# A change to a kernel

A Trainium2 kernel in raw Bass. Each change is traced through the code before it is run; then its result is given, and at the end why.

## The inputs

From the reference program:

~~~python
D_MODEL = 1024
BATCH = 1
SEQ = 2048
DEPTH = 2
DEC_BATCH = 1
DEC_SEQ = 64
PAST_LEN = 2048
CHUNK = 64
HEAD_DIM = 64
QBLK = 128
BRANCH_W = D_MODEL // 2
H_A = BRANCH_W // HEAD_DIM
A_BACK_CHUNKS = 8
A_WINDOW = A_BACK_CHUNKS * CHUNK
A_REL_CLIP = 128
H_B = BRANCH_W // HEAD_DIM
FORGET_BIAS_INIT = 4.0
H_C = BRANCH_W // HEAD_DIM
KV_C = max(1, H_C // 4)
C_WINDOW = 128
C_BACK_CHUNKS = C_WINDOW // CHUNK
H_D = BRANCH_W // HEAD_DIM
H_IDX = 4
D_IDX = 64
TOPK_MAX = 256
NUM_BUCKETS = 32
T5_MAX_DISTANCE = 128
NORM_EPS = 1e-6
NEG_INF = -1e30
N_AB = DEPTH - DEPTH // 2
N_CD = DEPTH // 2
D_A = H_A * HEAD_DIM
D_B = H_B * HEAD_DIM
D_C = H_C * HEAD_DIM
D_D = H_D * HEAD_DIM
D_MIX = D_A + D_B
AB_SIZES = (D_A, D_A, D_A, D_A, D_B, D_B, D_B, D_B, H_B)
CD_SIZES = (D_C, KV_C * HEAD_DIM, KV_C * HEAD_DIM, D_C, D_D, HEAD_DIM, HEAD_DIM, H_IDX * D_IDX, D_IDX, H_IDX, D_D)
P_AB = sum(AB_SIZES)
P_CD = sum(CD_SIZES)
kernel_name = 'hybrid_chunk_stream_encoder_step'
~~~

The reference program's inputs, by name, type and shape:

~~~text
x_prompt: float32 [1, 2048, 1024]
x_sample: float32 [1, 64, 1024]
cache_a_k: float32 [1, 1, 512, 8, 64]
cache_a_v: float32 [1, 1, 512, 8, 64]
cache_b_k: float32 [1, 1, 2048, 8, 64]
cache_b_v: float32 [1, 1, 2048, 8, 64]
cache_b_logf: float32 [1, 1, 2048, 8]
cache_c_k: float32 [1, 1, 128, 2, 64]
cache_c_v: float32 [1, 1, 128, 2, 64]
cache_d_k: float32 [1, 1, 2048, 64]
cache_d_v: float32 [1, 1, 2048, 64]
cache_d_idx: float32 [1, 1, 2048, 64]
norm_g: float32 [2, 1024]
w_in_ab: float32 [1, 1024, 4104]
b_forget: float32 [1, 8]
a_rel_table: float32 [1, 257, 8]
w_out_ab: float32 [1, 1024, 1024]
w_in_cd: float32 [1, 1024, 2756]
sinks_c: float32 [1, 8]
w_out_cd: float32 [1, 1024, 1024]
t5_table: float32 [32, 16]
final_g: float32 [1024]
~~~

## The kernel

This version passes the check below. Parts that the changes do not touch are left out, as marked.

~~~python
import numpy as np
import concourse.bass as bass
from concourse import mybir
from contextlib import ExitStack
F32 = mybir.dt.float32
BF16 = mybir.dt.bfloat16
F32R = mybir.dt.float32r
I32 = mybir.dt.int32
ALU = mybir.AluOpType
ACT = mybir.ActivationFunctionType
AX = mybir.AxisListType
P = 128
D = 1024
KT = D // P
SEQ = 2048
NB = SEQ // P + 1
LAST = NB - 1
OWN = 64
ROWS = NB * P
HD = 64
PAIR = 2 * HD
HALF = D // 2
BANK = 512
CHUNK_TILES = BANK // P
TOPK = 256
NIDX = 4
RC = -(-ROWS // BANK)
TW = 448
TUNITS = HALF // P * RC
VW_W = 2 * HD + HD + NIDX
KC_U, KD_U, QI_U = 0, RC, 2 * RC
QG2_UNITS = 2 * TUNITS + 2 * NB
NEG = -1e30
LOWEST = -3.0e38
EPS = 1e-6
FIRST_SEL = 2
N_SIGN = 6
SEL_BLOCKS = [*range(FIRST_SEL + 1, NB - N_SIGN + 1), FIRST_SEL, *range(NB - N_SIGN + 1, NB)]
# ... lines 39 to 49 left out
def rows_of(ap):
    return ap.rearrange("(b p) c -> p b c", p=P)
class Ctx:
    pass
def allocate(nc, stack, prefix):
    sems = []
    def give_back():
        nc.clear_and_free_semaphores(sems)
# ... lines 58 to 63 left out
    def sem(name):
        sems.append(nc.alloc_semaphore(f"{prefix}_{name}"))
        return sems[-1]
    return sb, ps, sem
class BiasTiles:
    def __init__(self, nc, d, sb, ps, sem):
# ... lines 70 to 83 left out
        self.loaded, self.lines, self.rel, self.stored, self.flipped, self.kept, self.out = (sem(n) for n in (
# ... lines 85 to 89 left out
    def load(self, sp):
        d = self.d
        sp.dma_start(self.rev[:], d.a_rev).then_inc(self.loaded, 16)
        sp.dma_start(self.t5[:], d.t5_t).then_inc(self.loaded, 16)
        sp.dma_start(self.mask[:], d.mask_a).then_inc(self.loaded, 16)
        sp.dma_start(self.flip[:], d.flip).then_inc(self.loaded, 16)
    def move(self, sp):
        d, (LA, LT) = self.d, self.lengths
        sp.wait_ge(self.lines, 2 + len(d.t5_runs))
        sp.dma_start(d.line_a, self.line_a).then_inc(self.stored, 16)
        sp.dma_start(d.line_t, self.line_t[:]).then_inc(self.stored, 16)
        sp.wait_ge(self.rel, 1)
        sp.dma_start(d.line_d, self.line_d).then_inc(self.stored, 16)
        sp.wait_ge(self.stored, 48)
# ... lines 104 to 112 left out
    def reverse(self, pe, n):
        k, h, c0, c1 = self.pieces[n]
        if n == 0:
            pe.wait_ge(self.loaded, 64)
# ... lines 117 to 122 left out
    def draw(self, dve):
        nc, H, line_t, t5 = self.nc, self.H, self.line_t, self.t5
        dve.wait_ge(self.loaded, 64)
# ... lines 126 to 132 left out
    def keep(self, dve, n):
        k, h, c0, c1 = self.pieces[n]
        dve.wait_ge(self.flipped, n + 1)
        dst, src = self.tile[k][:, h, c0:c1], self.bank[n % 4][:, 0:c1 - c0]
        by_tile = lambda ap: ap.rearrange("p (t c) -> p t c", c=P)
        if k == 0:
            self.nc.vector.tensor_tensor(dst, src, self.mask[:, c0:c1], ALU.add).then_inc(self.kept, 1)
# ... lines 140 to 142 left out
        else:
            self.nc.vector.tensor_copy(dst, src).then_inc(self.kept, 1)
def first_norm(nc, d, h_hi, h_lo, wf, bf):
    with ExitStack() as st:
        sb, ps, sem = allocate(nc, st, "norm1")
# ... lines 148 to 163 left out
        G = KT // CHUNK_TILES
# ... lines 165 to 168 left out
        with nc.Block() as block:
# ... lines 170 to 208 left out
            def _(pool):
# ... lines 210 to 212 left out
                def leave(b):
                    pool.wait_ge(rounded, b + 1)
                    rows = slice(b * P, (b + 1) * P)
# ... lines 216 to 230 left out
            def _(pe):
                pe.wait_ge(consts, 32)
                for b in range(NB):
                    pe.wait_ge(scaled, b + 1)
                    for q in range(G):
# ... lines 236 to 238 left out
                        for k in range(CHUNK_TILES):
                            f = (q * CHUNK_TILES + k) * P
# ... lines 241 to 245 left out
            def _(dve):
# ... lines 247 to 253 left out
                for b in range(NB):
# ... lines 255 to 258 left out
                    for q in range(G):
                        u = b * G + q
                        dve.wait_ge(turned, u + 1)
                        ks = slice(q * CHUNK_TILES, (q + 1) * CHUNK_TILES)
                        nc.vector.tensor_tensor(h[b % 2][:, ks, :],
                                                pT[u % 4][:].rearrange("p (k n) -> p k n", k=CHUNK_TILES),
                                                g[:, ks].unsqueeze(2).broadcast_to([P, CHUNK_TILES, P]),
                                                ALU.mult).then_inc(kept, 1)
                    for n in pieces_behind(b):
                        tiles.keep(dve, n)
def group_units(kind):
# ... lines 270 to 277 stand in the diff
    turns = len(groups) // 2
    def load(sp):
        with sp.Fori(0, passes) as i:
# ... lines 281 to 287 stand in the diff
        with pe.Fori(0, passes) as i:
# ... lines 289 to 296 stand in the diff
                        w = min(BANK, ROWS - r * BANK)
                        last = nc.tensor.matmul(pA[s][:, 0:w], W[j % 2][:, k, c * P:(c + 1) * P],
                                                hT[:, k, r * BANK:r * BANK + w], start=(k == 0), stop=(k == KT - 1))
                    else:
                        last = nc.tensor.matmul(pA[s][:, 0:w], hT[:, k, r * P:(r + 1) * P],
                                                W[j % 2][:, k, 0:w], start=(k == 0), stop=(k == KT - 1))
                last.then_inc(mm, 1)
                if u == NU - 1 or units[u + 1][0] != j:
                    pe.wait_ge(mm, i * NU + u + 1)
                    pe.sem_inc(w_free[j % 2], 1)
    def evacuate(eng, mine, scalar):
        for s in mine:
            eng.sem_inc(ev[s], 1)
        if scalar:
            for s in range(2):
                eng.sem_inc(stored[s], 16)
        with eng.Fori(0, passes) as i:
            for u, (j, n, c, r) in enumerate(units):
                w = BANK if groups[j][0] == "T" else groups[j][1]
                s = ring.slot(u)
                if s in mine:
                    eng.wait_ge(mm, i * NU + u + 1)
                    eng.wait_ge(stored[s], ring.before(i, u) * 16 + 16)
                    if scalar:
                        nc.scalar.activation(stage[s][:, 0:w], pA[s][:, 0:w], ACT.Copy).then_inc(ev[s], 1)
                    else:
                        nc.vector.tensor_copy(stage[s][:, 0:w], pA[s][:, 0:w]).then_inc(ev[s], 1)
                if scalar:
                    eng.wait_ge(ev[s], ring.through(i, u) + 1)
                    eng.dma_start(dests[j](i, n), stage[s][:, 0:w]).then_inc(stored[s], 16)
        if scalar:
            for s in range(2):
# ... lines 329 to 335 stand in the diff
    GW = BANK // 2
    PASSES, GROUPS = 2, 4 * HALF // GW
    with ExitStack() as st:
        sb, ps, sem = allocate(nc, st, "ab")
        raw = sb("W_raw", [P, KT, GW])
        W_hi = [sb(f"W_hi{j}", [P, KT, GW], F32R) for j in range(2)]
        W_lo = [sb(f"W_lo{j}", [P, KT, GW], F32R) for j in range(2)]
# ... lines 343 to 352 left out
        raw_in, rounded, split, mm, passed_sp, passed_dve = (sem(n) for n in (
            "raw_in", "w_rounded", "w_split", "products", "passed_sp", "passed_dve"))
        nf_split, nf_out = sem("nf_split"), sem("nf_out")
        w_free = [sem(f"w_free{j}") for j in range(2)]
        ev = [sem(f"staged{s}") for s in range(2)]
        stored = [sem(f"stored{s}") for s in range(2)]
        chunks = [(c, min(BANK, ROWS - c)) for c in range(0, ROWS, BANK)]
        units = []
        for j in range(GROUPS):
            mine = [(c, r) for c in range(GW // P) for r in range(RC)] if j < GROUPS // 2 else [(0, b) for b in range(NB)]
# ... lines 363 to 365 left out
        turns = GROUPS // 2
        PREFETCH = 2
        def dest(i, j, n):
            kind, half = j // 2, j % 2
            if kind < 2:
                return (d.q1, d.k1)[kind][bass.ds(i, 1), half * (GW // P * RC) + n].rearrange("g p c -> (g p) c")
            return (d.gate1, d.v1)[kind - 2][bass.ds(i, 1), n * P:(n + 1) * P, half * GW:(half + 1) * GW
# ... lines 373 to 380 left out
        def round_group(act, i, j):
            act.wait_ge(raw_in, i * (GROUPS * 16) + j * 16 + 16)
            act.wait_ge(w_free[j % 2], i * turns + j // 2 + 1)
# ... lines 384 to 388 left out
        def evacuate(eng, mine, scalar, prepare):
            for s in mine:
                eng.sem_inc(ev[s], 1)
            if scalar:
                for s in range(2):
                    eng.sem_inc(stored[s], 16)
            prepare(eng, 0, 0)
            with eng.Fori(0, PASSES) as i:
                for u, (j, n, c, r) in enumerate(units):
                    w = TW if j < GROUPS // 2 else GW
                    s = ring.slot(u)
                    if s in mine:
                        eng.wait_ge(mm, i * NU + u + 1)
                        eng.wait_ge(stored[s], ring.before(i, u) * 16 + 16)
                        if scalar:
                            nc.scalar.activation(stage[s][:, 0:w], pA[s][:, 0:w], ACT.Copy).then_inc(ev[s], 1)
                        else:
                            nc.vector.tensor_copy(stage[s][:, 0:w], pA[s][:, 0:w]).then_inc(ev[s], 1)
                    if scalar:
                        eng.wait_ge(ev[s], ring.through(i, u) + 1)
                        eng.dma_start(dest(i, j, n), stage[s][:, 0:w]).then_inc(stored[s], 16)
                    if n == PREFETCH:
                        prepare(eng, i + (j + 1) // GROUPS, (j + 1) % GROUPS)
            if scalar:
                for s in range(2):
                    eng.wait_ge(stored[s], PASSES * ring.per_pass[s] * 16 + 16)
        with nc.Block() as block:
            @block.sync
            def _(sp):
                def load(at, i, j):
                    if not isinstance(at, int) or at > 0:
                        sp.wait_ge(split, at)
                        sp.sem_inc(passed_sp, 1)
                    src = d.w_ab[bass.ds(i * GROUPS + j, 1)].rearrange("g (k p) c -> p (g k) c", p=P)
                    sp.dma_start(raw[:], src).then_inc(raw_in, 16)
# ... lines 424 to 453 left out
            def _(pe):
                for k in range(2):
                    pe.sem_inc(w_free[k], 1)
# ... lines 457 to 465 left out
                with pe.Fori(0, PASSES) as i:
                    for u, (j, n, c, r) in enumerate(units):
# ... lines 468 to 470 left out
                        pe.wait_ge(ev[s], ring.before(i, u) + 1)
                        if j < GROUPS // 2:
                            w = min(TW, ROWS - r * TW)
                            cols, rows = slice(c * P, (c + 1) * P), slice(r * TW, r * TW + w)
# ... lines 475 to 480 left out
                        last.then_inc(mm, 1)
                        if u == NU - 1 or units[u + 1][0] != j:
                            pe.wait_ge(mm, i * NU + u + 1)
                            pe.sem_inc(w_free[j % 2], 1)
# ... lines 485 to 520 left out
HEADS = 8
GROUP = BANK // P
# ... lines 523 to 613 left out
def attention_by_keys(nc, d, caches, q_src, k_src, v_src, ck_src, cv_src, out_dst):
# ... lines 615 to 621 left out
    with ExitStack() as st:
        sb, ps, sem = allocate(nc, st, "attAB")
# ... lines 624 to 626 left out
        NST = 3
# ... lines 628 to 670 left out
        def item_loads(sp, h, n):
# ... lines 672 to 676 left out
            elif h:
                sp.wait_ge(q_split, h)
            src = (k_src, q_src, ck_src)[n](h)
            for half in (slice(0, HD), slice(HD, P)):
# ... lines 681 to 684 left out
                sp.dma_start(dst, src).then_inc(raw_in[m % 2], 16)
        def forget_loads(sp, h):
# ... lines 687 to 689 left out
            for dst, src in ((k_b[j][FORGET:AUX, 0:SEQ], d.nf[0, :, g, 0:SEQ]),
                             (k_b[j][FORGET:AUX, SEQ:ROWS], d.nf[1, :, g, SEQ:ROWS]),
                             (c_b[j][FORGET:AUX, :], d.nf[1, :, g, 0:SEQ])):
                sp.dma_start(dst.bitcast(F32), src).then_inc(forget_in[j], 16)
# ... lines 694 to 717 left out
        def split_queries(dve, h):
# ... lines 719 to 723 left out
            nc.vector.scalar_tensor_tensor(q_a[j][HD:P, :], raw[m % 2][HD:P, 0:ROWS], HD ** -0.5,
                                           q_a[j][HD:P, :].bitcast(F32), ALU.mult, ALU.subtract).then_inc(q_split, 1)
# ... lines 726 to 742 left out
        with nc.Block() as block:
            @block.sync
            def _(sp):
                sp.dma_start(ident[:], d.ident).then_inc(ident_in, 16)
                for h in range(NH):
                    if kinds[h] == "A":
                        bias_loads(sp, h)
                    for n in range(ITEMS):
                        item_loads(sp, h, n)
                        if h == 0 and n == 1:
                            for dst, src in ((identb, d.identb), (tri, d.tri), (tri_t, d.tri_t)):
                                sp.dma_start(dst[:], src).then_inc(consts, 16)
# ... lines 755 to 787 left out
            def _(pe):
# ... lines 789 to 794 left out
                def maximum(m):
# ... lines 796 to 798 left out
                    if m == 0 or plan.units[plan.maxima[m - 1][0]][0] != h:
                        pe.wait_ge(k_split, 2 * h + 1)
                        pe.wait_ge(q_split, h + 1)
# ... lines 802 to 844 left out
                def scores(c):
# ... lines 846 to 852 left out
                    for x, (t, i0, n, at) in enumerate(pieces):
                        hi, lo, ks = operands(h, blocks[0], t)
                        w = plan.wide[u]
                        cols = slice((blocks[0] + i0) * P, (blocks[0] + i0) * P + n * w)
# ... lines 857 to 919 left out
            def _(act):
                def exponent(c):
# ... lines 922 to 925 left out
                    src = p_t[c % 2] if kind_of(c) == "B" else s_t[c % NST]
                    nc.scalar.activation(pt[c % NPT][:, 0:w], src[:, 0:w], ACT.Exp).then_inc(exped, 1)
# ... lines 928 to 954 left out
            def _(dve):
                def reduce(m):
# ... lines 957 to 959 left out
                    out, src = mx[u % 2][:, i, nth:nth + 1], p_s[g % 3][:, 0:n * P]
                    h, blocks = plan.units[u]
                    if kinds[h] == "B":
                        nc.vector.tensor_reduce(out, src, AX.X, ALU.max).then_inc(s_free, 1)
# ... lines 964 to 1069 left out
class BlockPlan:
    def __init__(self, kind, n_cache):
# ... lines 1072 to 1113 left out
        turns = lambda b: range(-(-self.tiles[b] // CHUNK_TILES)) if kind == "D" else range(0)
# ... lines 1115 to 1159 left out
def attention_by_blocks(nc, d, kind, q_first, key_srcs, out_dst):
# ... lines 1161 to 1167 left out
    NRAW, NPT, NST, NMASK, NES = 4, 4, 3, 3, 8
    with ExitStack() as st:
        sb, ps, sem = allocate(nc, st, "att" + kind)
# ... lines 1171 to 1181 left out
        q_raw = [sb(f"q_raw{k}", [P, HEADS, P]) for k in range(NRAW)]
# ... lines 1183 to 1219 left out
        q_in = [sem(f"q_in{k}") for k in range(NRAW)]
# ... lines 1221 to 1227 left out
        def key_loads(sp, m):
            g, n = items[m]
            own, cached = key_srcs(g)[0:2]
            for half in (slice(0, HD), slice(HD, P)):
                if n == 1:
                    sp.dma_start(raw[m][half, :], cached).then_inc(raw_in[m], 16)
                else:
                    sp.dma_start(raw[m][half, :].rearrange("p (r c) -> p r c", c=BANK), own).then_inc(raw_in[m], 16)
        def query_loads(eng, b):
            c = plan.block[b]
            if b >= NRAW:
                eng.wait_ge(q_split, b - NRAW + 1)
                eng.wait_ge(q_copied, b - NRAW + 1)
            for half in (slice(0, HD), slice(HD, P)):
                for odd in range(2):
                    src = d.qg2[q_first:q_first + TUNITS].rearrange("(c r) p n -> r p c n", r=RC)[
                        c // CHUNK_TILES, odd * HD:(odd + 1) * HD, :, c % CHUNK_TILES * P:(c % CHUNK_TILES + 1) * P]
                    dst = q_raw[b % NRAW][half].rearrange("p (c o) n -> p c o n", o=2)[:, :, odd, :]
                    eng.dma_start(dst, src).then_inc(q_in[b % NRAW], 16)
        def mask_loads(sp, b):
# ... lines 1248 to 1253 left out
            src = d.adm2[:, (1 - c) * P:2 * P] if c < FIRST_SEL else d.select[c, :, 0:w]
            sp.dma_start(msk[b % NMASK][:, 0:w], src).then_inc(mask_in[b % NMASK], 16)
# ... lines 1256 to 1272 left out
        with nc.Block() as block:
# ... lines 1274 to 1304 left out
            def _(pool):
                own = {}
                def prepare(b):
# ... lines 1308 to 1313 left out
                    nc.gpsimd.tensor_tensor(q_a[s][HD:P], q_raw[b % NRAW][HD:P], q_a[s][HD:P].bitcast(F32), ALU.subtract
                                            ).then_inc(q_split, 1)
                    pool.wait_ge(q_split, b + 1)
# ... lines 1317 to 1367 left out
            def _(pe):
# ... lines 1369 to 1392 left out
                def fill(f):
# ... lines 1394 to 1396 left out
                    if f == plan.fills_of[u][0]:
                        pe.wait_ge(q_split, b + 1)
# ... lines 1399 to 1503 left out
            def _(act):
# ... lines 1505 to 1509 left out
                def round_queries(b):
                    act.wait_ge(q_in[b % NRAW], 64 * (b // NRAW + 1))
                    if b >= NQ:
                        act.wait_ge(t_done, chunks_of_block(b - NQ)[-1] + 1)
                    nc.scalar.activation(q_a[b % NQ][:], q_raw[b % NRAW][:], ACT.Copy).then_inc(q_rounded, 1)
                    nc.scalar.activation(q_b[b % NQ][:], q_raw[b % NRAW][0:AUX], ACT.Copy, scale=only_q[:, 0:1]).then_inc(q_copied, 1)
# ... lines 1516 to 1534 left out
                def exponent(c):
# ... lines 1536 to 1541 left out
                    src = s_t[plan.biased[c] % NST] if plan.by_dve[c] else p_t[c % 2]
                    w = GROUP * plan.wide[plan.units[plan.chunks[c][0]][0]]
                    nc.scalar.activation(pt[c % NPT][:, 0:w], src[:, 0:w], ACT.Exp).then_inc(exped, 1)
# ... lines 1545 to 1581 left out
            def _(dve):
# ... lines 1583 to 1594 left out
                def reduce(f):
# ... lines 1596 to 1599 left out
                    for m in parts:
                        _, i, nth, a, n, is_near, at = plan.parts[m]
                        h = x * GROUP + i
                        if is_near and kind == "D":
                            if m == plan.parts_of[u][-1] - GROUP + 1:
                                dve.wait_ge(near_q, b + 1)
                            src = near[b % 2][:, h, (2 - n) * P:2 * P]
                        elif is_near:
                            src = bias[:, h, (2 - n) * P:2 * P]
                        else:
                            if m == plan.parts_of[u][0]:
                                dve.wait_ge(mask_in[b % NMASK], 16 * (b // NMASK + 1))
                            src = msk[b % NMASK][:, a * P:(a + n) * P]
# ... lines 1613 to 1617 left out
                def negate(u):
                    nths = 1 + max(plan.parts[m][2] for m in plan.parts_of[u])
                    hi, lo = (shift[u % 2][:, :, SHIFT + x:SHIFT + x + 1] for x in range(2))
                    cols = mx[u % 2][:, :, 0:nths] if kind == "D" else mx[u % 2][:, :, 0:2]
# ... lines 1622 to 1624 left out
                    nc.vector.tensor_reduce(nm[u % 2][:, :, 0:1], cols, AX.X, ALU.max, negate=True).then_inc(negated, 1)
                    nc.vector.tensor_reduce(nm[u % 2][:, :, 1:2].bitcast(F32R), cols, AX.X, ALU.max).then_inc(negated, 1)
                    if u >= 2:
                        dve.wait_ge(row_turned, u - 1)
                    nc.vector.tensor_reduce(hi, cols, AX.X, ALU.max, negate=True).then_inc(negated, 1)
# ... lines 1630 to 1632 left out
                def add_bias(c):
# ... lines 1634 to 1641 left out
                    if kind == "C":
                        src = bias_t[:, n, hs, 0:w]
                    elif n < 2:
                        dve.wait_ge(near_k, b + 1)
                        src = near_t[b % 2][:, n, hs, 0:w]
                    else:
                        dve.wait_ge(mask_kept, plan.masks_before[b + 1])
                        src = msk_t[b % 2][:, t * P:t * P + w].unsqueeze(1).broadcast_to([P, GROUP, w])
                    view = lambda ap: ap[:, 0:GROUP * w].rearrange("p (h n) -> p h n", n=w)
                    nc.vector.tensor_tensor(view(s_t[y % NST]), view(p_t[c % 2]), src, ALU.add).then_inc(t_biased, 1)
# ... lines 1652 to 1709 left out
def mix_out(nc, d, tag, o_dram, gate_of, w_dram, x_dram, g_dram, hT, rows_dram):
    final = hT is None
    with ExitStack() as st:
        sb, ps, sem = allocate(nc, st, tag)
# ... lines 1714 to 1727 left out
        NRAW = len(raw)
# ... lines 1729 to 1731 left out
        G = KT // CHUNK_TILES
# ... lines 1733 to 1735 left out
        consts, fixed, passed_sp = sem("consts"), sem("fixed"), sem("passed_sp")
        w_rounded, w_split = sem("w_rounded"), sem("w_split")
        w_in = [sem(f"w_in{k}") for k in range(NRAW)]
        (rows_in, x_in, sig, gated, mixed, m_turned, m_rounded, m_kept, multiplied, added, squared, varied, rooted, normed,
         h_turned, h_kept, stored) = ([sem(f"{n}{k}") for k in pair] for n in (
# ... lines 1741 to 1767 left out
        with nc.Block() as block:
            @block.sync
            def _(sp):
                def weights():
                    for k in range(KT):
                        sp.dma_start(raw[k % NRAW][:], w_dram[k * P:(k + 1) * P, :]).then_inc(w_in[k % NRAW], 16)
                def load(n, s):
# ... lines 1775 to 1779 left out
                    sp.sem_inc(passed_sp, 1)
# ... lines 1781 to 1787 left out
                def load_x(n, s):
                    rows = bass.ds((n * 2 + s) * P, P)
                    sp.wait_ge(normed[s], n)
                    sp.sem_inc(passed_sp, 1)
                    sp.wait_ge(stored[s], n * 16)
                    sp.sem_inc(passed_sp, 1)
# ... lines 1794 to 1798 left out
            def _(act):
# ... lines 1800 to 1812 left out
                def lead(n, s):
                    if is_first(n, s):
# ... lines 1815 to 1817 left out
                        for k in range(KT):
                            if k == KT - 4:
                                round_mixed(0, 0)
                            act.wait_ge(w_in[k % NRAW], 16 * (k // NRAW + 1))
# ... lines 1822 to 1826 left out
                def trail(n, s):
# ... lines 1828 to 1830 left out
                    if final:
                        act.wait_ge(stored[s], n * 16)
                    else:
                        act.dma_start(rows_dram[bass.ds((n * 2 + s) * P, P), :], x[s][:]).then_inc(stored[s], 16)
# ... lines 1835 to 1837 left out
                    if final:
                        act.wait_ge(h_kept[s], n + 1)
                        act.dma_start(rows_dram[bass.ds((n * 2 + s) * P, P), :], xn[s][:]).then_inc(stored[s], 16)
                in_turn(act, lead, trail)
                act.wait_ge(stored[0], (LAST // 2 + 1) * 16)
                act.wait_ge(stored[1], (LAST // 2) * 16)
# ... lines 1844 to 1862 left out
            def _(pe):
# ... lines 1864 to 1876 left out
                def multiply(n, s):
                    pe.wait_ge(m_kept[s], n * G + G)
                    pe.wait_ge(added[s], n * G)
                    for q in range(G):
                        if is_first(n, s) and q == 1:
                            lead(0, 1)
                        for k in range(KT):
                            if is_first(n, s) and q == 0:
                                pe.wait_ge(w_split, k + 1)
                            out, cols = pY[s * G + q][:], slice(q * BANK, (q + 1) * BANK)
# ... lines 1887 to 1907 left out
            def _(dve):
# ... lines 1909 to 1924 left out
                def keep_mixed(n, s):
                    for q in range(G):
                        dve.wait_ge(m_rounded[s], n * G + q + 1)
                        ks = slice(q * CHUNK_TILES, (q + 1) * CHUNK_TILES)
                        nc.vector.tensor_tensor(m_lo[s][:, ks, :], pM[q][:].rearrange("p (k n) -> p k n", k=CHUNK_TILES),
                                                m_hi[s][:, ks, :].bitcast(F32), ALU.subtract).then_inc(m_kept[s], 1)
                def keep_normed(n, s):
                    for q in range(G):
                        dve.wait_ge(h_turned[s], n * G + q + 1)
                        ks = slice(q * CHUNK_TILES, (q + 1) * CHUNK_TILES)
                        nc.vector.tensor_tensor(hT[:, ks, bass.ds((n * 2 + s) * P, P)],
                                                pH[q][:].rearrange("p (k n) -> p k n", k=CHUNK_TILES),
                                                g[:, ks].unsqueeze(2).broadcast_to([P, CHUNK_TILES, P]),
                                                ALU.mult).then_inc(h_kept[s], 1)
                def trail(n, s):
# ... lines 1940 to 1950 left out
                    elif not is_first(n, s):
# ... lines 1952 to 1955 left out
def project_index(nc, d, hT):
    with ExitStack() as st:
        sb, ps, sem = allocate(nc, st, "ix")
        W = [sb("W0", [P, KT, BANK]), sb("W1", [P, KT, VW_W])]
        stage = [sb(f"stage{s}", [P, BANK]) for s in range(2)]
        pA = [ps(f"pA{s}") for s in range(2)]
        sems = project_semaphores(sem)
        with nc.Block() as block:
            load, multiply, evacuate = project(
                nc, sems, hT, W, pA, stage, 1, [("T", BANK), ("N", VW_W)],
                lambda i, j: (d.w_idx, d.w_vw)[j].rearrange("(k p) c -> p k c", p=P),
                [lambda i, n: d.kq[n], lambda i, b: d.vw[b * P:(b + 1) * P, :]])
# ... lines 1968 to 1975 left out
def index_scores(nc, d, sc):
    with ExitStack() as st:
        sb, ps, sem = allocate(nc, st, "is")
        wi = sb("wi", [P, NB, NIDX])
        adm = sb("adm", [P, P])
        q_raw = [sb(f"q_raw{k}", [P, NIDX, P]) for k in range(2)]
        q2 = [sb(f"q2_{k}", [P, NIDX, P], F32R) for k in range(2)]
        k_raw = sb("k_raw", [P, RC * BANK])
        kp_hi, ks_hi = sb("kp_hi", [P, ROWS], F32R), sb("ks_hi", [P, SEQ], F32R)
        kp_lo, ks_lo = sb("kp_lo", [P, ROWS], F32R), sb("ks_lo", [P, SEQ], F32R)
        rl = [sb(f"relu{k}", [P, BANK]) for k in range(3)]
        pD = [ps(f"pD{k}") for k in range(4)]
        loaded, dots, relud, summed, masked = (sem(n) for n in ("loaded", "dots", "relud", "summed", "masked"))
        k_in, k_rounded, k_split, q_rounded, q_split, cleared = (sem(n) for n in (
            "k_in", "k_rounded", "k_split", "q_rounded", "q_split", "cleared"))
        q_in = [sem(f"q_in{k}") for k in range(2)]
        units = []
        for n, b in enumerate(SEL_BLOCKS):
            for h in range(NIDX):
                for a in range(0, b + 1, CHUNK_TILES):
                    w = min(CHUNK_TILES, b + 1 - a)
                    units.append((n, h, a, w, h == NIDX - 1 and a + w == b + 1))
        first_of = {}
        last_of = {}
        for u, (n, h, a, w, e) in enumerate(units):
            first_of.setdefault(n, u)
# ... lines 2002 to 2033 stand in the diff
                for u, (n, h, a, w, _) in enumerate(units):
                    b = SEL_BLOCKS[n]
                    if u == first_of[n]:
                        pe.wait_ge(k_split, 1 if b < LAST else 2)
                        pe.wait_ge(q_split, n + 1)
                    if u >= 4:
                        pe.wait_ge(relud, u - 3)
                    kh, kl = (kp_hi, kp_lo) if b < LAST or a == LAST else (ks_hi, ks_lo)
                    ks = slice(a * P, (a + w) * P)
                    out = pD[u % 4][:, 0:w * P]
                    nc.tensor.matmul(out, q2[n % 2][:, h, :], kh[:, ks], start=True, stop=False)
# ... lines 2045 to 2050 stand in the diff
            def _(act):
                def queries(n):
                    act.wait_ge(q_in[n % 2], (n // 2 + 1) * 16 * 2 * NIDX)
                    if n >= 2:
                        act.wait_ge(dots, last_of[n - 2] + 1)
                    nc.scalar.activation(q2[n % 2][:], q_raw[n % 2][:], ACT.Copy).then_inc(q_rounded, 1)
                def round_keys(m):
# ... lines 2058 to 2063 stand in the diff
                    if u == first_of[n]:
                        if n + 1 < NSEL:
                            queries(n + 1)
                        if n == 2:
                            round_keys(1)
                    act.wait_ge(dots, u + 1)
                    if u >= 3:
                        act.wait_ge(summed, u - 2)
                    nc.scalar.activation(rl[u % 3][:, 0:w * P], pD[u % 4][:, 0:w * P], ACT.Relu).then_inc(relud, 1)
            @block.vector
            def _(dve):
                def queries(n):
                    dve.wait_ge(q_in[n % 2], (n // 2 + 1) * 16 * 2 * NIDX)
                    dve.wait_ge(q_rounded, n + 1)
                    lo = slice(HD, PAIR)
                    nc.vector.tensor_tensor(q2[n % 2][lo], q_raw[n % 2][lo], q2[n % 2][lo].bitcast(F32), ALU.subtract
                                            ).then_inc(q_split, 1)
                def split_keys(m):
                    dve.wait_ge(k_in, (m + 1) * 32)
                    dve.wait_ge(k_rounded, m + 1)
                    hi, lo, w = keys[m]
                    nc.vector.tensor_tensor(lo[0:HD], k_raw[0:HD, 0:w], hi[0:HD].bitcast(F32), ALU.subtract
                                            ).then_inc(k_split, 1)
                split_keys(0)
                queries(0)
                dve.wait_ge(loaded, 32)
                for u, (n, h, a, w, end) in enumerate(units):
                    b = SEL_BLOCKS[n]
                    dst = sc[n][:, a * P:(a + w) * P]
                    weight = wi[:, b, h:h + 1]
                    if u == first_of[n]:
                        if n + 1 < NSEL:
                            queries(n + 1)
                        if n == 2:
                            split_keys(1)
                    dve.wait_ge(relud, u + 1)
                    if h == 0:
# ... lines 2101 to 2105 left out
                    if end:
                        dve.wait_ge(summed, u + 1)
                        diag = sc[n][:, b * P:(b + 1) * P]
                        nc.vector.tensor_tensor(diag, diag, adm[:], ALU.add).then_inc(masked, 1)
def top_k(nc, d, sc, sem, sb):
# ... lines 2111 to 2127 left out
    out = [sc[n][:].bitcast(BF16)[:, 0:(b + 1) * P] for n, b in enumerate(SEL_BLOCKS)]
# ... lines 2129 to 2137 left out
    widths = [(b + 1) * P for b in SEL_BLOCKS]
# ... lines 2139 to 2191 left out
    def masks(dve):
        tail = slice(NOWN, NSEL)
# ... lines 2194 to 2254 left out
    def take_sides(act, n):
# ... lines 2256 to 2259 left out
        elif n >= 2:
# ... lines 2261 to 2266 left out
    def send(sp, n):
        sp.wait_ge(outed, n + 1)
        sp.dma_start(d.select[SEL_BLOCKS[n], :, 0:widths[n]], out[n]).then_inc(sent, 16)
    return search, signs, masks, set_widths, take_sides, leave, send, sent
def project_cd(nc, d, hT, sc):
    with ExitStack() as st:
        sb, ps, sem = allocate(nc, st, "cd")
        W = [sb(f"W{j}", [P, KT, BANK]) for j in range(2)]
        stage = [sb(f"stage{s}", [P, BANK]) for s in range(2)]
# ... lines 2276 to 2282 stand in the diff
        last_of = {TUNITS - 1: 0, 2 * TUNITS - 1: 1}
        rows = d.qg2.rearrange("u p c -> (u p) c")
        STEPS, LEAD, PACE, EARLY, TILES = 32, 4, 0.56, 4, 6
        in_step = [[] for _ in range(STEPS)]
        in_mask = [[] for _ in range(NSEL + 1)]
        u = 0
        while int(LEAD + u * PACE) < STEPS:
# ... lines 2290 to 2295 left out
        for n, b in enumerate(SEL_BLOCKS):
            tiles += b + 1
            while u < QG2_UNITS and tiles >= TILES:
                in_mask[n + 1].append(u)
                u += 1
                tiles -= TILES
        in_mask[NSEL] += range(u, QG2_UNITS)
        with nc.Block() as block:
            _, multiply, _ = project(nc, sems, hT, W, pA, stage, 1, groups, None, None)
            @block.sync
# ... lines 2306 to 2312 stand in the diff
                    if u in last_of:
                        load(last_of[u] + 2)
                load(0)
                load(1)
                for s in range(STEPS):
                    for u in in_step[s]:
                        store(u)
                for u in in_mask[0]:
# ... lines 2321 to 2325 left out
                for s in range(2):
                    sp.wait_ge(stored[s], QG2_UNITS // 2 * 16)
# ... lines 2328 to 2330 left out
            def _(act):
                for bank in range(BANKS):
                    act.sem_inc(ev[bank], 1)
                def evacuate(u):
                    act.wait_ge(mm, u + 1)
                    if u >= 2:
                        act.wait_ge(stored[u % 2], u // 2 * 16)
                    w = ROWS - (RC - 1) * BANK if u < 2 * TUNITS and u % RC == RC - 1 else BANK
                    scale = HD ** -0.5 if u < 2 * TUNITS else 1.0
                    nc.scalar.activation(stage[u % 2][:, 0:w], pA[u % BANKS][:, 0:w], ACT.Copy, scale=scale
                                         ).then_inc(ev[u % BANKS], 1)
# ... lines 2342 to 2363 left out
def t5_runs():
    half, exact, far = 16, 8, 128
    rel = np.arange(384) - 255
    n = np.abs(rel)
    large = exact + (np.log(np.maximum(n, 1).astype(np.float32) / np.float32(exact))
                     / np.float32(np.log(far / exact)) * np.float32(half - exact)).astype(np.int32)
    bucket = np.where(rel > 0, half, 0) + np.where(n < exact, n, np.minimum(large, half - 1))
    cuts = [0] + [m for m in range(1, 384) if bucket[m] != bucket[m - 1]] + [384]
    return [(a, b, int(bucket[a])) for a, b in zip(cuts[:-1], cuts[1:])]
def encoder_step(nc, d):
    d.t5_runs = t5_runs()
    def units_of(units, first, rows):
        return units[bass.ds(first, RC), rows].rearrange("r p c -> p r c")
    def half(j):
        return slice(j * HD, (j + 1) * HD)
# ... lines 2379 to 2387 left out
    cols = lambda h: slice(h % HEADS * HD, (h % HEADS + 1) * HD)
    attention_by_keys(nc, d, {"A": d.cache_a_k.shape[1] // P, "B": SEQ // P},
                      lambda h: units_of(d.q1[h // HEADS], h % HEADS // 2 * RC, half(h % 2)),
                      lambda h: units_of(d.k1[h // HEADS], h % HEADS // 2 * RC, half(h % 2)),
                      lambda h: (tiles_of(d.v1[h // HEADS][0:SEQ, cols(h)]), d.v1[h // HEADS][SEQ:ROWS, cols(h)]),
                      lambda h: cached[h // HEADS][0][cols(h), :],
                      lambda h: tiles_of(cached[h // HEADS][1][:, cols(h)]),
                      lambda p: rows_of(d.o[:, p * PAIR:(p + 1) * PAIR]))
# ... lines 2396 to 2414 left out
def kernel(**inputs):
# ... lines 2416 to 2442 left out
    cols = _np.concatenate([_np.arange(g * HALF, (g + 1) * HALF) for g in (0, 1, 3, 2, 4, 5, 7, 6)])
# ... lines 2444 to 2448 left out
    qc, kc, vc, gc, qd, kd, vd, qi, ki, wi, gd = [w[:, s:e] for s, e in zip(cut[:-1], cut[1:])]
# ... lines 2450 to 2468 left out
    adm = _np.where(low & (key >= P // 2), NEG, 0.0).astype(_np.float32)
# ... lines 2470 to 2497 left out
    y, logf, k1, v1, kq, vw = (r.results[0]["t_" + n] for n in outs)
# ... lines 2499 to 2507 left out
    kq = rows_first(kq)
# ... lines 2509 to 2517 left out
~~~

## The check

Each version is built for the chip and then run in the instruction-level simulator with its race detector on. The run must end, and the outputs must be finite and agree with the reference within bounds. A version can fail by a data race, a semaphore race, a deadlock, NaN or inf, wrong values, a read of memory that it has not written, or a refusal by the build. The simulator fills memory that was never written with NaN and refuses most reads of bytes that still belong to an earlier tile.

## Change 1, to the kernel above

~~~diff
--- before.py
+++ after.py
@@ -270,8 +270,12 @@
     if kind == "T":
         return [(c, r) for c in range(HALF // P) for r in range(RC)]
     return [(0, b) for b in range(NB)]
+def load_columns(sp, W, src, w_cols):
+    for c in range(CHUNK_TILES):
+        cols = slice(c * P, (c + 1) * P)
+        sp.dma_start(W[:, :, cols], src[:, :, cols]).then_inc(w_cols[c], 16)
 def project(nc, sems, hT, W, pA, stage, passes, groups, w_view, dests):
-    w_in, w_free, mm, ev, stored, passed_sp = sems
+    w_in, w_cols, w_free, mm, ev, stored, passed_sp = sems
     units = [(j, n, c, r) for j, (kind, _) in enumerate(groups) for n, (c, r) in enumerate(group_units(kind))]
     NU = len(units)
     ring = Ring(NU, len(pA))
@@ -281,7 +285,10 @@
             for j, (kind, w) in enumerate(groups):
                 sp.wait_ge(w_free[j % 2], i * turns + j // 2 + 1)
                 sp.sem_inc(passed_sp, 1)
-                sp.dma_start(W[j % 2][:, :, 0:w], w_view(i, j)).then_inc(w_in[j % 2], 16)
+                if j == 0:
+                    load_columns(sp, W[0], w_view(i, 0), w_cols)
+                else:
+                    sp.dma_start(W[j % 2][:, :, 0:w], w_view(i, j)).then_inc(w_in[j % 2], 16)
     def multiply(pe):
         for k in range(2):
             pe.sem_inc(w_free[k], 1)
@@ -289,8 +296,10 @@
             for u, (j, n, c, r) in enumerate(units):
                 kind, w = groups[j]
                 s = ring.slot(u)
-                if n == 0:
-                    pe.wait_ge(w_in[j % 2], (i * turns + j // 2) * 16 + 16)
+                if j == 0 and r == 0:
+                    pe.wait_ge(w_cols[c], 16)
+                elif j and n == 0:
+                    pe.wait_ge(w_in[j % 2], 16 * (j // 2 + j % 2))
                 pe.wait_ge(ev[s], ring.before(i, u) + 1)
                 for k in range(KT):
                     if kind == "T":
@@ -329,7 +338,7 @@
                 eng.wait_ge(stored[s], passes * ring.per_pass[s] * 16 + 16)
     return load, multiply, evacuate
 def project_semaphores(sem, banks=2):
-    return ([sem(f"w_in{j}") for j in range(2)], [sem(f"w_free{j}") for j in range(2)],
+    return ([sem(f"w_in{j}") for j in range(2)], [sem(f"w_cols{c}") for c in range(CHUNK_TILES)], [sem(f"w_free{j}") for j in range(2)],
             sem("products"), [sem(f"staged{s}") for s in range(banks)], [sem(f"stored{s}") for s in range(2)],
             sem("passed_sp"))
 def project_ab(nc, d, h_hi, h_lo, wf, bf):
@@ -2002,32 +2011,31 @@
             last_of[n] = u
         keys = ((kp_hi, kp_lo, ROWS), (ks_hi, ks_lo, SEQ))
         place = {(n, h, a): u for u, (n, h, a, w, e) in enumerate(units)}
+        halves = (slice(0, HD), slice(HD, PAIR))
+        def query_loads(eng, n, into):
+            b = SEL_BLOCKS[n]
+            c = b % CHUNK_TILES * P
+            for half in into:
+                for h in range(NIDX):
+                    u = QI_U + h // 2 * RC + b // CHUNK_TILES
+                    eng.dma_start(q_raw[n % 2][half, h, :], d.kq[u, halves[h % 2], c:c + P]).then_inc(q_in[n % 2], 16)
         with nc.Block() as block:
             @block.sync
             def _(sp):
-                halves = (slice(0, HD), slice(HD, PAIR))
                 ki = d.kq[KD_U:KD_U + RC, HD:PAIR]
                 for half in halves:
                     sp.dma_start(k_raw[half].rearrange("p (r c) -> p r c", c=BANK), ki.rearrange("r p c -> p r c")
                                  ).then_inc(k_in, 16)
-                sp.dma_start(wi[:], rows_of(d.vw)[:, :, 3 * HD:VW_W]).then_inc(loaded, 16)
-                sp.dma_start(adm[:], d.adm).then_inc(loaded, 16)
-                def queries(n):
-                    b = SEL_BLOCKS[n]
-                    c = b % CHUNK_TILES * P
-                    if n >= 2:
-                        sp.wait_ge(q_split, n - 1)
-                    for half in halves:
-                        for h in range(NIDX):
-                            u = QI_U + h // 2 * RC + b // CHUNK_TILES
-                            sp.dma_start(q_raw[n % 2][half, h, :], d.kq[u, halves[h % 2], c:c + P]).then_inc(q_in[n % 2], 16)
-                queries(0)
-                queries(1)
+                for n in range(2):
+                    query_loads(sp, n, halves[0:1])
+                    if n == 0:
+                        sp.dma_start(adm[:], d.adm).then_inc(loaded, 16)
                 sp.wait_ge(k_split, 1)
                 for half in halves:
                     sp.dma_start(k_raw[half, 0:SEQ], d.cache_idx).then_inc(k_in, 16)
                 for n in range(2, NSEL):
-                    queries(n)
+                    sp.wait_ge(q_split, n - 1)
+                    query_loads(sp, n, halves)
             @block.tensor
             def _(pe):
                 pe.wait_ge(cleared, 2)
@@ -2045,6 +2053,7 @@
                     nc.tensor.matmul(out, q2[n % 2][:, h, :], kl[:, ks], start=False, stop=True).then_inc(dots, 1)
             @block.gpsimd
             def _(pool):
+                pool.dma_start(wi[:], rows_of(d.vw)[:, :, 3 * HD:VW_W]).then_inc(loaded, 16)
                 nc.gpsimd.memset(kp_lo[HD:P, :].bitcast(F32), 0.0).then_inc(cleared, 1)
                 nc.gpsimd.memset(ks_lo[HD:P, :].bitcast(F32), 0.0).then_inc(cleared, 1)
             @block.scalar
@@ -2058,6 +2067,8 @@
                     act.wait_ge(k_in, (m + 1) * 32)
                     hi, lo, w = keys[m]
                     nc.scalar.activation(hi[:], k_raw[:, 0:w], ACT.Copy).then_inc(k_rounded, 1)
+                for n in range(2):
+                    query_loads(act, n, halves[1:2])
                 round_keys(0)
                 queries(0)
                 for u, (n, h, a, w, _) in enumerate(units):
@@ -2276,7 +2287,7 @@
         BANKS = 8
         pA = [ps(f"pA{s}") for s in range(BANKS)]
         sems = project_semaphores(sem, BANKS)
-        w_in, w_free, mm, ev, stored, passed_sp = sems
+        w_in, w_cols, w_free, mm, ev, stored, passed_sp = sems
         w_view = lambda j: d.w_cd[j].rearrange("(k p) c -> p k c", p=P)
         search, signs, masks, set_widths, take_sides, leave, send, sent = top_k(nc, d, sc, sem, sb)
         groups = [("T", BANK), ("T", BANK), ("N", BANK), ("N", BANK)]
@@ -2306,7 +2317,10 @@
             def _(sp):
                 def load(j):
                     sp.wait_ge(w_free[j % 2], j // 2 + 1)
-                    sp.dma_start(W[j % 2][:], w_view(j)).then_inc(w_in[j % 2], 16)
+                    if j == 0:
+                        load_columns(sp, W[0], w_view(0), w_cols)
+                    else:
+                        sp.dma_start(W[j % 2][:], w_view(j)).then_inc(w_in[j % 2], 16)
                 def store(u):
                     sp.wait_ge(ev[u % BANKS], u // BANKS + 2)
                     sp.dma_start(rows[u * P:(u + 1) * P, :], stage[u % 2][:]).then_inc(stored[u % 2], 16)
~~~

### Trace

**Step 1. Hunks in order.**
- Hunk 1 adds `load_columns`, which makes four DMAs into column quarters of `W`, each on its own `w_cols[c]`. `project` unpacks seven semaphore entries.
- Hunk 2: `load` in `project` sends group 0 through `load_columns`; other groups stay on `w_in[j % 2]`.
- Hunk 3: `multiply` waits `w_cols[c]` at `r == 0` for j=0, otherwise `w_in[j % 2]` with a new constant.
- Hunk 4: `project_semaphores` returns four more semaphores.
- Hunk 5: in `index_scores`, `query_loads` moves out of the sync block; sync loads the lower halves of blocks 0 and 1 and `adm`.
- Hunk 6: `wi` is loaded from the gpsimd queue.
- Hunk 7: the scalar queue loads the upper halves of blocks 0 and 1.
- Hunks 8 and 9: `project_cd` unpacks seven entries; its own `load` uses `load_columns` for j=0.

**Step 2. Do tuple order and callers agree?** The return order is `w_in`, `w_cols`, `w_free`, "products", "staged", "stored", "passed_sp". Both unpacks read `w_in, w_cols, w_free, mm, ev, stored, passed_sp`. The printed callers are `project_index` and `project_cd`; `project_ab` makes its own semaphores. Seven against seven agrees. The four extra semaphores go through `sem`, whose list is given back by `nc.clear_and_free_semaphores(sems)`. In `project_cd` the tuple is 2+4+2+1+8+2+1 = 20 semaphores, plus those of `top_k`, against the 256 on the core (the Trainium skill's overview page), of which some are reserved. The `top_k` names are left out, but nothing printed brings that near the limit.

**Step 3. Does group 0 read only columns that have landed?** `load_columns` writes `W[:, :, cols]` for c = 0..3, columns 0–127, 128–255, 256–383, 384–511. Both callers have group 0 as `("T", BANK)`, width 512, so four quarters cover it. RC is ceil(2176/512) = 5, so the units are (0,0)…(0,4),(1,0)…(3,4), 20 in all.
- Unit 0, (0,0): `pe.wait_ge(w_cols[0], 16)`, then `W[j % 2][:, k, c * P:(c + 1) * P]` with c=0 reads columns 0–127 for all eight k.
- Unit 7, (1,2): no new wait; the wait at unit 5 covered column 1.
- Unit 19, (3,4): covered by unit 15's wait on `w_cols[3]`.

Each `w_cols[c]` receives exactly one DMA of 16, and the wait is for the full 16. The Trainium skill's page on DMA says that only the full count means that the data landed. That is satisfied without relying on the order of the four transfers.

**Step 4. Does the constant 16 survive a second pass?** The wait has no `i` term, so two passes would break it. `project_index` passes 1 and `project_cd` passes 1. One trip only, so the question does not arise.

**Step 5. Are the `w_in` constants right?** The wait is `16 * (j // 2 + j % 2)`.
- j=1: 16·(0+1) = 16; `w_in[1]` has had one load.
- j=2: 16·(1+0) = 16; `w_in[0]` no longer counts group 0, so group 2 is its first load, 16.
- j=3: 16·(1+1) = 32; second load on `w_in[1]`.

The old formula gave 32 for j=2, and the missing 16 is the load that moved to `w_cols`. In `project_index` only j=1 applies. Could loads 1 and 3 mix on `w_in[1]`? Load 3 waits `w_free[1]` at 2, which the PE raises only after `pe.wait_ge(mm, ...)` at the end of group 1, past its wait for 16. No mixing.

**Step 6. Is W[0] overwritten early by group 2?** `load` waits `w_free[0]` at 2. The first increment is the PE's preset, the second follows the completion of unit 19. By then the PE has waited on all four `w_cols`, so both the earlier writes and the reads are ordered before the new load.

**Step 7. Are the sliced operands legal?** In `project_index` the source is `d.w_idx.rearrange("(k p) c -> p k c", p=P)`, sliced `[:, :, cols]`; destination dim 0 is 128 partitions, then 8 by 128 fp32, contiguous runs of 512 bytes. In `project_cd`, `w_view(0)` has the one-argument form that the local lambda declares. Partitions come only from dim 0.

**Step 8. Query halves from two queues.** Per block `query_loads` makes one DMA per half and head. For n=0: sync issues 4 (partitions 0–63), scalar issues 4 (64–127). `q_in[0]` ends at 8·16 = 128, and the waits are (0//2+1)·16·2·4 = 128 on both ACT and DVE. All eight are needed, so neither queue's share can stand in for the other's. Same for n=1 on `q_in[1]`.

Could block 2's increments on `q_in[0]` help block 0's wait? `sp.wait_ge(q_split, n - 1)` is 1 for n=2; `q_split` reaches 1 only after DVE has passed 128 and `q_rounded` ≥ 1, hence after ACT passed 128 too. Block 2 is issued afterwards, total 256, wait 256. n=3 needs `q_split` 2 likewise. The last n follows the same form, with the sync queue issuing all eight.

That chain also orders overwriting: `q_raw[0]` is read by ACT's copy and then by DVE's subtract, whose completion is the awaited increment.

**Step 9. Sources and names.** `halves` now stands before the block, and the key loads still use it. The address `d.kq[u, halves[h % 2], c:c + P]` is unchanged. `query_loads` takes `eng`, sync or scalar; both may issue DMAs. In the scalar block its loop follows the local definitions and precedes `round_keys(0)`, so it waits on nothing.

**Step 10. `wi` on gpsimd.** `loaded` gets 16 from `adm` and 16 from `wi`; `dve.wait_ge(loaded, 32)` needs both, and precedes `weight = wi[:, b, h:h + 1]`. The source `d.vw` and the queries' `d.kq` are written by the preceding `project_index`, and now gpsimd and scalar read them. The printed `evacuate` ends on full waits for `stored`, in scalar's form; the block end between the stages is not printed as code. The next instructions on gpsimd are memsets of `kp_lo` and `ks_lo` upper halves, disjoint from `wi`. DVE's port lock can delay SWDGE descriptor writing, but holds it only for one instruction.

**Step 11. Any cycle?** Scalar's DMAs need nothing. `round_keys(0)` waits `k_in` 32, from sync's first two loads. DVE then raises `k_split`, sync goes on to the second key load, and `q_split` 1 frees block 2. ACT's `queries(n + 1)` for block 1 needs loads already issued. No loop of waits appears.

**Step 12. Weighing.** No fault was found. The riskiest new access is the PE's read of a column quarter of `W[0]`, closed by `pe.wait_ge(w_cols[c], 16)`; next is the split query load, closed by the count of 128. The remaining risk lies in the unseen block boundary and in left-out lines that could use the old counts. The forecast is a pass.

Verdict before the run: it passes the check (chance of passing: 88 in 100).

### Result

The version failed with a semaphore race.

~~~text
SemaphoreRace: SP (I-19301) increments semaphore 100:is_loaded from 16 to 32 and is not ordered after Pool (I-21116)'s wait for it >= 16, which can be met by Pool (I-19973) (incremented it to 16) and also by this update: on hardware the wait may pass after either.
~~~

## Trying a fix

SP's I-19301 takes `is_loaded` from 16 to 32, and Pool's I-19973 took it to 16. In `index_scores`, these are the `adm` load on sync and the `wi` load that hunk 6 put on gpsimd. Nothing orders one after the other. Pool's I-21116 waits for 16; the printed Pool block has no wait, so it is likely emitted where the block closes, for Pool's own DMA. Either load can supply that 16, so the wait proves nothing about `wi`. DVE's wait for 32 does not help Pool. The fault is hunk 6's shared `loaded`. A separate semaphore for `wi` leaves one source per count and keeps the queue split. `q_in` is shared by SP and ACT too, but ACT waits for both shares, and later loads follow through `q_split`.

~~~diff
--- before.py
+++ after.py
@@ -1996,4 +1996,5 @@
         pD = [ps(f"pD{k}") for k in range(4)]
         loaded, dots, relud, summed, masked = (sem(n) for n in ("loaded", "dots", "relud", "summed", "masked"))
+        wi_in = sem("wi_in")
         k_in, k_rounded, k_split, q_rounded, q_split, cleared = (sem(n) for n in (
             "k_in", "k_rounded", "k_split", "q_rounded", "q_split", "cleared"))
@@ -2054,5 +2055,5 @@
             @block.gpsimd
             def _(pool):
-                pool.dma_start(wi[:], rows_of(d.vw)[:, :, 3 * HD:VW_W]).then_inc(loaded, 16)
+                pool.dma_start(wi[:], rows_of(d.vw)[:, :, 3 * HD:VW_W]).then_inc(wi_in, 16)
                 nc.gpsimd.memset(kp_lo[HD:P, :].bitcast(F32), 0.0).then_inc(cleared, 1)
                 nc.gpsimd.memset(ks_lo[HD:P, :].bitcast(F32), 0.0).then_inc(cleared, 1)
@@ -2098,5 +2099,6 @@
                 split_keys(0)
                 queries(0)
-                dve.wait_ge(loaded, 32)
+                dve.wait_ge(loaded, 16)
+                dve.wait_ge(wi_in, 16)
                 for u, (n, h, a, w, end) in enumerate(units):
                     b = SEL_BLOCKS[n]
~~~

After the patch `loaded` receives only the 16 of `adm` and `wi_in` only the 16 of `wi`, so a Pool wait for 16 has one possible source. DVE waits for both before it reads `wi` or `adm`, so no data ordering is lost. One more semaphore is allocated and given back through the same list. The remaining risk is a second fault hidden behind this one, most plausibly at the `q_in` counts shared by sync and scalar. Chance of passing: 83 in 100.

The patched version passed the check.

The run confirms that the separate `wi_in` removes the race and that no other fault stops this check, on the simulator only, since the patched version was not run on a chip. It cures the fault and keeps the `wi` load on gpsimd, at the price of one semaphore and one DVE wait. The sharing of `q_in` passed unchanged. Where Pool's wait is emitted remains unproven, and no hunk was tested alone.

## Why change 1 failed

An increment that a wait for at least a count did not count is harmless to that wait if it is ordered after the wait, or after the increments that the wait counted. Here neither holds: the message reports that SP's increment is not ordered after Pool's wait, and no printed line orders the `adm` load after the increment of the `wi` load. Before the change both loads stood on SP, so Pool had no load on `loaded` to wait for.

Harm on a chip is unclear: DVE's reads of `wi` and `adm` stayed behind 32, and what Pool does after its wait is not printed.

The trace in hindsight. Step 10 went wrong. It quoted `dve.wait_ge(loaded, 32)`, found that it "needs both", and left `loaded` there, as if DVE's printed wait were the only one on it. Its arithmetic is right, but it never asked whether Pool, which becomes an issuer of a DMA in this block, would itself have to wait on that DMA's semaphore.

The diff shows the cue: `adm` stays on SP, `wi` moves to gpsimd, and both keep `then_inc(loaded, 16)`.

Step 8 did examine two queues sharing `q_in`; its closing by the full 128 holds, and the patched version keeps that sharing. Step 12 ranked the column loads and the query split as the riskiest and left out `loaded`, and its forecast of a pass was wrong.

To carry over. When one of two DMAs that share a semaphore moves to another engine's queue, give it a semaphore of its own, as the patch does here; if they still share, at the least check every wait on that semaphore below the full sum, including one that the issuing engine may make for its own DMA: each increment that the wait does not count must be ordered after the wait or after the increments that it counts. A consumer's wait for the full sum does not clear such a wait.
